# A change to a kernel

A Trainium2 kernel in Tile. Each change is traced through the code before it is run; then its result is given, and at the end why.

## The inputs

From the reference program:

~~~python
D_MODEL = 1024
BATCH = 1
SEQ = 512
DEPTH = 2
HEAD_DIM = 64
ROT_DIM = HEAD_DIM // 4
ROPE_THETA = 500000.0
A_HEADS = (D_MODEL // 2) // (2 * HEAD_DIM)
B_HEADS = (D_MODEL // 2) // HEAD_DIM
KV_LORA = D_MODEL // 4
IDX_HEADS = 4
IDX_DIM = 64
TOPK_MAX = 256
QBLOCK = 128
C_WIDTH = D_MODEL // 2
CONV_W = 3
POOL_WINDOWS = (2, 4, 8, 16)
POOL_WIDTH = D_MODEL // 2
POOL_GROUP = POOL_WIDTH // len(POOL_WINDOWS)
MEM_LEN = 256
X_HEADS = 4
X_HEAD_DIM = D_MODEL // 8
D_FF = 4 * D_MODEL
EPS = 1e-6
N_EVEN = (DEPTH + 1) // 2
N_ODD = DEPTH // 2
EVEN_SPLITS = (A_HEADS * 2 * HEAD_DIM, A_HEADS * 2 * HEAD_DIM, A_HEADS * 2 * HEAD_DIM,
               B_HEADS * HEAD_DIM, KV_LORA, IDX_HEADS * IDX_DIM, IDX_DIM, IDX_HEADS)
EVEN_IN = sum(EVEN_SPLITS)
ODD_SPLITS = (C_WIDTH, C_WIDTH, C_WIDTH, POOL_WIDTH)
ODD_IN = sum(ODD_SPLITS)
DEPTH_2 = 1
MIX_WIDTH = D_MODEL
MLSTM_WIDTH = MIX_WIDTH // 2
ATTN_WIDTH = MIX_WIDTH - MLSTM_WIDTH
MLSTM_HEADS = 4
MLSTM_QKV_BLOCK = 4
def setup_inputs(seed=0):
    out = dict(first_inputs(seed))
    for name, value in second_inputs(seed + 1).items():
        if name != "x":
            out[name + "_2"] = value
    return out
def setup_inputs(seed=0):
    import zlib
    import numpy as np
    out = dict(_drawn_inputs(seed))
    spreads = {}
    factors = {'g_xattn': 8.0,
     'g_mem': 5.953,
     'gq_x': 8.0,
     'gk_x': 8.0,
     'g_kv_b': 5.274,
     'gq_b': 8.0,
     'gk_b': 7.635,
     'g_kidx': 3.253,
     'pool_scale': 3.425,
     'b_ada_2': 6.75,
     'norm1_g_2': 8.0,
     'conv_b_2': 8.0,
     'b_igate_2': 171.256,
     'b_fgate_2': 3.873,
     'mlstm_norm_g_2': 64.0,
     'mlstm_skip_2': 8.0,
     'q_norm_g_2': 8.0,
     'k_norm_g_2': 8.0,
     'rel_bias_2': 8.0,
     'norm2_g_2': 8.0,
     'b_router_2': 22.88}
    for name, (base, spread) in spreads.items():
        noise = np.random.default_rng([zlib.crc32(name.encode()), seed]).standard_normal(out[name].shape)
        drawn = base * np.exp(spread * noise) if base else spread * noise
        out[name] = jnp.asarray(drawn.astype(out[name].dtype))
    for name, factor in factors.items():
        out[name] = (out[name] * factor).astype(out[name].dtype)
    return out
~~~

## The kernel

This version passes the check below. Parts that the changes do not touch are left out, as marked.

~~~python
import math
from collections import deque
from contextlib import ExitStack
import numpy as np
import concourse.bass as bass
import concourse.tile as tile
from concourse import mybir
from concourse._compat import with_exitstack
F32 = mybir.dt.float32
F32R = mybir.dt.float32r
BF16 = mybir.dt.bfloat16
I32 = mybir.dt.int32
# ... lines 13 to 17 left out
D = 1024
S = 512
KT = D // 128
TT = S // 128
# ... lines 22 to 41 left out
class Net:
    def __init__(self, ctx, tc, a, out, stages=STAGES, tap=None):
# ... lines 44 to 52 left out
        self.experts = self.moe() if stages == ["moe"] else iter(())
# ... lines 54 to 68 left out
    def weave(self, main, *others):
        for _ in main:
            for g in others:
                next(g, None)
            self.tick()
    def evac(self, dst, src, scale=None):
# ... lines 75 to 81 left out
        else:
            nc.scalar.activation(dst, src, AF.Copy, scale=1.0 if scale is None else scale)
    def split(self, hi, lo, src, scale=None, eng=None):
        nc = self.nc
        eng = eng or nc.vector
        nc.scalar.activation(hi, src, AF.Copy, scale=1.0 if scale is None else scale)
        h = hi.bitcast(F32)
        if scale is None:
            eng.tensor_tensor(lo, src, h, op=OP.subtract)
        else:
            eng.scalar_tensor_tensor(lo, src, scale, h, op0=OP.mult, op1=OP.subtract)
# ... lines 93 to 97 left out
    def bank(self, shape, name):
        return self.ps.tile(shape, F32, tag="mm", name=name, bufs=6)
    def small(self, shape, tag, bufs=None):
        return self.sm.tile(shape, F32, tag=tag, name=tag, bufs=bufs)
    def wload(self, ap, kt, c):
# ... lines 103 to 112 left out
        self.split(hi, lo, raw, eng=nc.gpsimd if self.lo_pool and self.wflip else nc.vector)
# ... lines 114 to 131 left out
    def proj_tok(self, xh, xl, w, n, done, tiles=TT, kt=KT, group=TT):
# ... lines 133 to 136 left out
        for g in range(0, tiles, group):
            ps = {i: self.bank([128, n], "mm_tok") for i in range(g, min(g + group, tiles))}
            for c, (wh, wl) in enumerate(ws):
                for i, p in ps.items():
                    o = slice(i * 128, (i + 1) * 128)
# ... lines 142 to 146 left out
                yield
    def proj_feat(self, xh, xl, w, m, kt=KT, n=S, order=None):
        order = order or range(kt)
        per = max(1, CH // (kt * 128))
        for c in range(0, m, per):
            g = min(per, m - c)
            wh, wl = self.wload([w[:, c * 128:(c + g) * 128]], kt, g * 128)
            for j in range(g):
                ps = self.bank([128, n], "mm_feat")
                s = slice(j * 128, (j + 1) * 128)
                for k in order:
                    self.mm3(ps, wh[:, k, s], wl[:, k, s], xh[:, k], xl[:, k], k == order[0], k == order[-1])
                yield c + j, ps
# ... lines 160 to 164 left out
    def bcast_rows(self, cols, n=TT):
        nc = self.nc
        dg = self.wk.tile([128, n, 128], F32, tag="ss", name="diag", bufs=1)
        for t in range(n):
            nc.vector.tensor_scalar(dg[:, t], self.ident, cols[:, t:t + 1], None, op0=OP.mult)
        pb = self.bank([128, n * 128], "mm_bc")
# ... lines 171 to 188 left out
    def norm(self, gcol, row=False, src=None, n=S, xh=None, xl=None, even=False):
        src = self.xT if src is None else src
# ... lines 191 to 193 left out
        ss = self.squares(src, n, lambda k: self.split(xh[:, k], xl[:, k], src[:, k], gcol[:, k:k + 1]), even)
        rs, rb = self.rms_cols(ss, n, row)
        return xh, xl, rs, rb
    def rms_cols(self, ss, n, row):
# ... lines 198 to 203 left out
        nc.vector.tensor_scalar(v, pc, 1.0 / D, EPS, op0=OP.mult, op1=OP.add)
# ... lines 205 to 213 left out
    def setup(self):
# ... lines 215 to 225 left out
        self.xT = self.res.tile([128, KT, S], F32, name="xT")
        self.par = cp.tile([128, NCOL], F32, name="par")
        nc.scalar.dma_start(self.par, a["par"])
        for k in range(0, KT, 2):
            nc.sync.dma_start(self.xT[:, k:k + 2], a["xT"][k * 128:(k + 2) * 128].rearrange("(k p) s -> p k s", p=128))
# ... lines 231 to 261 left out
    def add_x(self, m, ps):
        self.nc.vector.tensor_tensor(self.xT[:, m], self.xT[:, m], ps, op=OP.add)
# ... lines 264 to 297 left out
    def rope_gain(self, pool, nm, sin, cos):
# ... lines 299 to 301 left out
        for h in range(2):
            o = slice(8 * h, 8 * h + 8)
# ... lines 304 to 321 left out
    def head_norm(self, dst, ps, nh, e, rs, vec=False):
# ... lines 323 to 326 left out
        if not vec:
            nc.scalar.activation(dst.rearrange("p h e -> p (h e)"), ps, AF.Copy, scale=sc)
# ... lines 329 to 334 left out
    def scores(self, qT, kT, n, mask=None, mask_at=0):
        nc = self.nc
        ps = self.bank([128, n], "at_s")
        nc.tensor.matmul(ps, qT, kT, start=True, stop=True)
        if mask is not None:
            nc.tensor.matmul(ps[:, mask_at:], self.identb, mask, start=False, stop=True, skip_group_check=True)
# ... lines 341 to 353 left out
    def even_mixer(self):
        nc, a = self.nc, self.a
        with ExitStack() as c:
# ... lines 357 to 380 left out
            def ckv(i, ps):
                o = slice(i * 128, (i + 1) * 128)
# ... lines 383 to 392 left out
                nc.scalar.activation(ck.rearrange("p j c -> p (j c)"), ps[:, 0:256], AF.Copy, scale=r[:, 0:1])
                nc.scalar.activation(kk[:, 0], ps[:, 256:320], AF.Copy, scale=r[:, 1:2])
                self.rope(kk[:, 0:1], 1, *tab["g_kidx"], i)
                nc.gpsimd.tensor_copy(kk[:, 1:2], kk[:, 0:1])
                def turn():
                    pt = self.transposes([ck[:, 0], ck[:, 1], kk.rearrange("p h e -> p (h e)")])
                    for j in range(2):
                        self.split(ckT[0][:, j, o], ckT[1][:, j, o], pt[:, j], self.g("g_kv_b")[:, j:j + 1])
                    self.evac(kiT[:, o], pt[:, 2], self.g("g_kidx"))
                self.later(2, turn)
            def qi(i, ps):
                q4 = mp.tile([128, 4, 64], F32, tag="ck", name="q4", bufs=2)
                nc.scalar.activation(q4.rearrange("p h e -> p (h e)"), ps[:, 0:256], AF.Copy, scale=rs[:, i:i + 1])
# ... lines 406 to 417 left out
            def select():
                yield
                isc = [None]
                for i in range(1, TT):
                    n = (i + 1) * 128
                    acc = mp.tile([128, n], F32, name=f"isc{i}")
                    for h in range(4):
                        b = slice(64 * (h % 2), 64 * (h % 2) + 64)
# ... lines 426 to 435 left out
                    yield
                for i in range(1, TT):
                    acc = isc[i]
                    for n in range(16):
# ... lines 440 to 442 left out
                        if n % 2:
                            yield
# ... lines 445 to 463 left out
            def proj_a():
                yield from self.proj_tok(xh, xl, w[:, 0:512], 512, heads(qaT, "gq_a", True))
                self.kaT = mp.tile([128, 4, S], F32, tag="kaT", name="kaT")
                yield from self.proj_tok(xh, xl, w[:, 512:1024], 512, heads(self.kaT, "gk_a", True))
                yield from self.proj_tok(xh, xl, w[:, 1024:1536], 512, values(va, True))
            kbT = mp.tile([128, 4, S], F32, name="kbT")
            vb = mp.tile([128, TT, S], F32, name="vb")
            def proj_b():
                wkv = a["w_kv_up_b"][0]
                yield from self.proj_tok(*ckT, wkv[:, 0:512], 512, heads(kbT, "gk_b", False), kt=2, group=1)
                yield from self.proj_tok(*ckT, wkv[:, 512:1024], 512, values(vb, False), kt=2, group=1)
                self.qbT = mp.tile([128, 4, S], F32, tag="e8", name="qbT")
                yield from self.proj_tok(xh, xl, w[:, 1536:2048], 512, heads(self.qbT, "gq_b", True), group=2)
            def attn_a():
                def norm_a(h, po, r0):
                    oa = self.wk.tile([128, TT, 128], F32, tag="hd", name="oa", bufs=4)
                    nc.scalar.activation(oa, po, AF.Copy)
# ... lines 481 to 490 left out
                    def turn():
                        pt = self.transposes([oa[:, t] for t in range(TT)])
                        self.split(yh[:, h], yl[:, h], pt.rearrange("p t c -> p (t c)"), self.g("g_sub_a"))
                    self.later(3, turn)
                def mix(h, i, po, r0, sums, p):
# ... lines 496 to 503 left out
                    def out():
                        for k in range(i + 1):
                            nc.tensor.matmul(po[:, i], PT[:, k], va[:, k, h * 128:(h + 1) * 128],
                                             start=k == 0, stop=k == i, skip_group_check=True)
                        if i == TT - 1:
                            norm_a(h, po, r0)
                    self.later(1, out)
                kaT = self.kaT
                for h in range(4):
                    po = self.bank([128, TT, 128], "mm_o")
                    r0 = self.small([128, TT], "a_r0")
                    for i in range(TT):
# ... lines 516 to 518 left out
                        for m in range(2):
                            b = slice(64 * m, 64 * m + 64)
                            ps = self.scores(qaT[b, h, i * 128:n], kaT[b, h, 0:n], n, self.caus, i * 128)
                            p.append(self.exp_rows(ps, n, sums[:, m:m + 1]))
                        self.later(1, lambda u=(h, i, po, r0, sums, p): mix(*u))
                        yield
            def attn_b():
                qbT = self.qbT
                for hp in range(4):
                    po = self.bank([128, S], "mm_o")
                    for i in range(TT):
                        n = (i + 1) * 128
                        P = []
                        for m in range(2):
                            b = slice(64 * m, 64 * m + 64)
# ... lines 534 to 536 left out
                        self.later(1, lambda u=(hp, i, po, P): mix_b(*u))
                        yield
            def mix_b(hp, i, po, P):
                n = (i + 1) * 128
                PT = []
                for m, (p, sums) in enumerate(P):
                    rr = self.small([128, 1], "b_r")
                    nc.vector.reciprocal(rr, sums)
                    if m:
                        nc.scalar.activation(p, p, AF.Copy, scale=rr)
# ... lines 547 to 549 left out
                def out():
                    for k in range(i + 1):
                        for m in range(2):
                            e = (2 * hp + m) * 64
                            nc.tensor.matmul(po[64 * m:64 * m + 64, i * 128:n], vb[:, k, e:e + 64], PT[m][:, k],
                                             start=k == 0, stop=k == i, skip_group_check=True)
                    if i == TT - 1:
                        self.split(yh[:, 4 + hp], yl[:, 4 + hp], po)
# ... lines 558 to 561 left out
            yh = self.xs.tile([128, KT, S], F32R, tag="xh", name="yh")
            yl = self.xs.tile([128, KT, S], F32R, tag="xl", name="yl")
            for j, _ in enumerate(pb):
                next(steps, None)
                if j < 8 or j % 2:
                    next(aa, None)
# ... lines 568 to 571 left out
            fill = iter(())
# ... lines 573 to 578 left out
            for m, ps in self.proj_feat(yh, yl, a["w_out_e"][0], KT):
                self.add_x(m, ps)
    def mem_kv(self, l, pool, tags):
# ... lines 582 to 591 left out
        yield
# ... lines 593 to 599 left out
        yield from self.proj_tok(mh, ml, a["wkv_x"][l][:, 0:512], 512, keys, tiles=2)
        yield from self.proj_tok(mh, ml, a["wkv_x"][l][:, 512:1024], 512,
                                 lambda i, ps: self.evac(v[:, i], ps, rs[:, i:i + 1]), tiles=2)
    def cross(self, l):
        nc, a = self.nc, self.a
        with ExitStack() as c:
# ... lines 606 to 613 left out
            fill = iter(())
# ... lines 615 to 618 left out
            yh = mp.tile([128, 4, S], F32R, name="yxh")
            yl = mp.tile([128, 4, S], F32R, name="yxl")
            def attend(i):
                o = slice(i * 128, (i + 1) * 128)
                po = self.bank([128, 4, 128], "mm_o")
                for hp in range(2):
                    ps = self.bank([128, 2, 256], "at_x")
# ... lines 626 to 638 left out
                    def turn(p=p, hp=hp):
                        PT = self.rows_T(p.rearrange("p m k -> p (m k)"), 4)
                        def out():
                            for m in range(2):
                                e = (2 * hp + m) * 128
                                for k in range(2):
                                    nc.tensor.matmul(po[:, 2 * hp + m], v[:, k, e:e + 128], PT[:, 2 * m + k],
                                                     start=k == 0, stop=k == 1, skip_group_check=True)
                            if hp == 1:
                                self.split(yh[:, :, o], yl[:, :, o], po)
# ... lines 649 to 659 left out
            while self.due:
                next(fill, None)
# ... lines 662 to 665 left out
            for m, ps in self.proj_feat(yh, yl, a["wo_x"][l], KT, kt=4):
# ... lines 667 to 669 left out
    def mlp(self, l):
        nc, a = self.nc, self.a
        G = 4
        with self.tc.tile_pool(name=f"mlp{l}", bufs=2) as hp, ExitStack() as c:
            self.lo_pool = False
            fill = iter(())
# ... lines 676 to 678 left out
            for f in range(0, 32, G):
                hh = hp.tile([128, G, S], F32R, tag="hh", name="hh")
                hl = hp.tile([128, G, S], F32R, tag="hl", name="hl")
                for j, ps in self.proj_feat(xh, xl, a["w_up"][l][:, f * 128:(f + G) * 128], G):
# ... lines 683 to 686 left out
                    self.split(hh[:, j], hl[:, j], u)
                for m, ps in self.proj_feat(hh, hl, a["w_down"][l][f * 128:(f + G) * 128], KT, kt=G):
                    self.add_x(m, ps)
                    if m % 2:
                        next(fill, None)
# ... lines 692 to 694 left out
    def odd_mixer(self):
        nc, a = self.nc, self.a
        with self.tc.tile_pool(name="mix1", bufs=2) as mp:
# ... lines 698 to 702 left out
            yh = mp.tile([128, KT, S], F32R, name="yh1", bufs=1)
            yl = mp.tile([128, KT, S], F32R, name="yl1", bufs=1)
# ... lines 705 to 708 left out
            for g in range(4):
# ... lines 710 to 723 left out
                def pooled(g=g, p=p):
                    ps = self.bank([128, S], "mm_p")
                    nc.tensor.matmul(ps, wpool[:, g], p, start=True, stop=True)
                    self.split(yh[:, 4 + g], yl[:, 4 + g], ps, self.g("pool_scale")[:, g:g + 1])
# ... lines 728 to 730 left out
            for c in range(4):
# ... lines 732 to 745 left out
                self.split(yh[:, c], yl[:, c], g2)
            self.drain()
            for m, ps in self.proj_feat(yh, yl, a["w_out_o"][0], KT):
                self.add_x(m, ps)
    def modulation(self, mp):
# ... lines 751 to 757 left out
        for g in range(3):
            ps = self.bank([128, 512], "mm_ada")
            for k in range(KT):
                wt = mp.tile([128, 2048], F32, tag="wada", name="wada", bufs=2)
                nc.sync.dma_start(wt, a["w_ada_2"][0, k * 128:(k + 1) * 128, g * 2048:(g + 1) * 2048])
                for j in range(4):
                    nc.tensor.matmul(ps[32 * j:32 * j + 1], cT[:, k:k + 1], wt[:, j * 512:(j + 1) * 512],
                                     start=k == 0, stop=k == KT - 1, skip_group_check=True,
                                     tile_position=(0, 32 * j))
                yield
# ... lines 768 to 770 left out
            yield
            pm = self.ps.tile([128, 16], F32, tag="tp", name="tp_m")
            for j in range(16):
                nc.tensor.matmul(pm[:, j:j + 1], row[:, j * 128:(j + 1) * 128], self.ones[0:1, 0:1],
                                 start=True, stop=True, skip_group_check=True)
            o = slice(16 * g, 16 * g + 16)
            nc.vector.tensor_tensor(mod[:, o], pm, self.g("b_ada_2")[:, o], op=OP.add)
    def norm_mod(self, gcol, i):
# ... lines 779 to 782 left out
        ss = self.squares(self.xT)
# ... lines 784 to 786 left out
        for k in range(KT):
            t = self.wk.tile([128, S], F32, tag="sq", name="nm")
            nc.scalar.activation(t, self.xT[:, k], AF.Copy, scale=gs[:, k:k + 1])
# ... lines 790 to 794 left out
    def mixer2(self):
# ... lines 796 to 801 left out
        with ExitStack() as c:
# ... lines 803 to 806 left out
            with tc.tile_pool(name="bias", bufs=1) as bp:
# ... lines 808 to 813 left out
                for j in range(2):
                    ps = self.bank([8, 512], "mm_b")
# ... lines 816 to 829 left out
            def part(off, nh, first):
                def done(i, ps):
                    o = slice(i * 128, (i + 1) * 128)
# ... lines 833 to 856 left out
            def tok():
                for c0, n, off, nh, first in ((1424, 384, 0, 6, 6), (1808, 384, 0, 4, 12), (2192, 384, 0, 0, 16)):
                    yield from self.proj_tok(xh, xl, w[:, c0:c0 + n], n, part(off, nh, first))
            self.weave(self.proj_tok(xh, xl, w[:, 1024:1424], 400, part(16, 6, 0)))
            cell = self.mlstm(mp, lp, gt, xm, og)
            prep = iter(lambda: next(cell), False)
            next(prep)
            nc.vector.memset(xm[:, :, 0:2], 0.0)
            nc.vector.memset(xm[:, :, 2 + S:], 0.0)
            for m, ps in self.proj_feat(xh, xl, w[:, 0:1024], 8):
# ... lines 867 to 870 left out
                next(prep, None)
# ... lines 872 to 878 left out
            yh = self.y = self.xs.tile([128, KT, S], F32R, tag="xh", name="yh"), \
                self.xs.tile([128, KT, S], F32R, tag="xl", name="yl")
            self.at = c2.enter_context(tc.tile_pool(name="mix2a", bufs=2))
            dil = self.dilated(qT, kT, v, tbd)
            for n in range(29):
                next(cell)
                if n % 5 in (0, 2, 4):
                    next(dil, None)
# ... lines 887 to 892 left out
            for _ in cell:
                next(proj)
# ... lines 895 to 898 left out
        for r in proj:
            if r:
                m, ps = r
                nc.vector.scalar_tensor_tensor(self.xT[:, m], ps, self.mod[:, 16 + m:17 + m], self.xT[:, m],
                                               op0=OP.mult, op1=OP.add)
                next(self.experts, None)
    def proj_late(self, xh, xl, w, m, early, late, group=4):
# ... lines 906 to 909 left out
        for c in range(m):
            ws[c] = self.wload([w[:, c * 128:(c + 1) * 128]], KT, 128)
            ps[c] = self.bank([128, S], "mm_feat")
            for j in range(0, len(early), 3):
                part(c, early[j:j + 3])
                if c < group:
                    yield None
            if c >= group - 1:
                for d in range(0 if c == group - 1 else c, c + 1):
                    part(d, late)
                    yield d, ps[d]
    def mlstm(self, mp, lp, gt, xm, og):
        nc, a = self.nc, self.a
        E = lp.tile([128, 3, 4, 4], F32, name="E")
        for j, nm in enumerate(("w_q_blk_2", "w_k_blk_2", "w_v_blk_2")):
            nc.scalar.dma_start(E[:, j], a[nm][0].rearrange("(c b) i j -> (b i) c j", c=4))
# ... lines 926 to 957 left out
        yield True
        for j in range(3):
            for h in range(4):
                nc.vector.tensor_tensor(bd[:, j, h].rearrange("p (b j) -> p b j", j=4),
                                        E[:, j, h, None].to_broadcast([128, 32, 4]),
                                        bm[:, :, None].to_broadcast([128, 32, 4]), op=OP.mult)
        yield True
# ... lines 965 to 989 left out
        yield True
# ... lines 991 to 995 left out
        for d in range(2):
            conv(1 + d)
            pb = self.bank([4, S], "mm_rb")
            pa = self.bank([4, S], "mm_ra")
            for t in range(TT):
                o = slice(t * 128, (t + 1) * 128)
                nc.tensor.matmul(pb[:, o], lf[:, d, t], tri[:, d], start=True, stop=True, skip_group_check=True)
                nc.tensor.matmul(pa[:, o], ig[:, d, t], self.ident, start=True, stop=False, skip_group_check=True)
                nc.tensor.matmul(pa[:, o], nlf[:, d, t], tri[:, d], start=False, stop=True, skip_group_check=True)
            for n in range(TT):
                t = n if d == 0 else TT - 1 - n
                o = slice(t * 128, (t + 1) * 128)
                rev = slice(None) if d == 0 else slice(None, None, -1)
# ... lines 1009 to 1013 left out
            yield True
        em = lp.tile([128, 2, TT, 4], F32, name="em")
        def columns():
            pm = self.ps.tile([128, 2, TT, 4], F32, tag="tp", name="tp_m")
            for d in range(2):
                for t in range(TT):
                    nc.tensor.matmul(pm[:, d, t], mr[:, d, t * 128:(t + 1) * 128], self.ident[0:4, 0:4],
                                     start=True, stop=True, skip_group_check=True)
# ... lines 1022 to 1026 left out
        yield True
        vm = lp.tile([128, TT, 4, 129], F32, name="vm")
        nc.vector.memset(vm[:, :, :, 128:129], 1.0)
        for t in range(TT):
            ps = self.bank([128, 4, 128], "mm_v")
# ... lines 1032 to 1035 left out
            yield t < TT - 1
        yh, yl = self.y
        def head(h):
            nm = lp.tile([128, 2, S], F32, tag="nm", name="nmr", bufs=2)
            for d in range(2):
                ps = self.bank([128, S], "mm_nm")
# ... lines 1042 to 1045 left out
            for j, dst, sc in ((0, q, None), (1, k, 128 ** -0.5)):
                ps = self.bank([128, S], "mm_bd")
# ... lines 1048 to 1051 left out
        yield False
        for h in range(4):
# ... lines 1054 to 1057 left out
            def blocks(j, h=h, nm=nm, q=q, k=k, P=P):
                ps = self.bank([128, S], "at_g")
# ... lines 1060 to 1075 left out
            def read(t, h=h, P=P, hm=hm, ss=ss):
                po = self.bank([128, 2, 129], "mm_lo")
                for d in range(2):
                    js = range(t, TT) if d else range(t + 1)
                    for j in js:
                        b = t if d else t + 1
                        nc.tensor.matmul(po[:, d], P[:, j, b * 128:(b + 1) * 128], vm[:, j, h], start=j == js[0],
                                         stop=j == js[-1], skip_group_check=True)
                dn = self.sm.tile([128, 2], F32, tag="ml_d", name="ml_d")
                nc.scalar.activation(dn, po[:, :, 128], AF.Abs)
                nc.vector.tensor_tensor(dn, dn, em[:, :, t, h], op=OP.max)
                nc.vector.reciprocal(dn, dn)
                nc.scalar.activation(hm[:, t], po[:, 0, 0:128], AF.Copy, scale=dn[:, 0:1])
                nc.vector.scalar_tensor_tensor(hm[:, t], po[:, 1, 0:128], dn[:, 1:2], hm[:, t],
# ... lines 1090 to 1092 left out
            def finish(h=h, hm=hm, ss=ss):
# ... lines 1094 to 1097 left out
                def turn():
                    pt = self.transposes([hm[:, t] for t in range(TT)])
                    y = self.wk.tile([128, S], F32, tag="hd", name="ym", bufs=4)
                    nc.scalar.activation(y, xc[:, h], AF.Copy, scale=self.g("mlstm_skip_2")[:, h:h + 1])
# ... lines 1102 to 1104 left out
                    self.split(yh[:, h], yl[:, h], y)
                self.later(2, turn)
            for j in range(TT):
                blocks(j)
                yield False
            if h < 3:
                ready = head(h + 1)
            yield False
            for t in range(TT):
# ... lines 1114 to 1116 left out
                yield False
    def dilated(self, qT, kT, v, tbd):
        nc, at = self.nc, self.at
        yh, yl = self.y
        d = tbd[:]
        tr = {}
        for hp in range(4):
# ... lines 1124 to 1127 left out
            po = self.bank([128, S], "mm_o")
            def out(hp, i, PT, po):
                for k in range(TT):
                    for m in range(2):
                        e = (2 * hp + m) * 64
                        nc.tensor.matmul(po[64 * m:64 * m + 64, i * 128:(i + 1) * 128], v[:, k, e:e + 64], PT[m][:, k],
                                         start=k == 0, stop=k == TT - 1, skip_group_check=True)
                if i == TT - 1:
                    back = lambda y: y.rearrange("p (t c) -> p t c", c=128)[:, :, ::-1]
                    self.split(yh[:, 4 + hp].rearrange("p (t c) -> p t c", c=128),
                               yl[:, 4 + hp].rearrange("p (t c) -> p t c", c=128), back(po))
            def turns(hp, i, p, po):
                PT = [self.rows_T(x, TT) for x in p]
                self.later(1, lambda: out(hp, i, PT, po))
            for i in range(TT):
                o = slice(i * 128, (i + 1) * 128)
                s = slice(384 - i * 128, 896 - i * 128)
# ... lines 1145 to 1147 left out
                for m in range(2):
                    b = slice(64 * m, 64 * m + 64)
                    ps = self.bank([128, S], "at_d")
# ... lines 1151 to 1159 left out
                nc.scalar.activation(p[1], p[1], AF.Copy, scale=rr[:, 1:2])
                self.later(3, lambda u=(hp, i, p, po): turns(*u))
                yield
    def moe(self):
        nc, a, tc, ctx = self.nc, self.a, self.tc, self.ctx
        E, CAP, NW = 16, 64, (11, 1, 3)
        if self.mod is None:
            with tc.tile_pool(name="mod", bufs=1) as p:
                for _ in self.modulation(p):
                    pass
        pool = lambda name, n, **k: ctx.enter_context(tc.tile_pool(name=name, bufs=n, **k))
        mo = pool("moe", 1)
        wpool = [pool("expw", NW[0])]
        sh, sc = self.mod[:, 24:32], self.mod[:, 32:40]
        gs = mo.tile([128, KT], F32, name="gs2")
        nc.vector.scalar_tensor_tensor(gs, sc, 1.0, self.g("norm2_g_2"), op0=OP.add, op1=OP.mult)
        wr = mo.tile([128, KT, E], F32, name="wr_r")
        nc.scalar.dma_start(wr, a["w_router_2"][0].rearrange("(k p) e -> p k e", p=128))
        wg = mo.tile([128, KT, 32], F32, name="wr_g")
        nc.vector.memset(wg, 0.0)
        nc.vector.tensor_tensor(wg[:, :, 0:E], wr, gs[:, :, None].to_broadcast([128, KT, E]), op=OP.mult)
        nc.vector.tensor_tensor(wr, wr, sh[:, :, None].to_broadcast([128, KT, E]), op=OP.mult)
        pb = self.bank([128, KT * E], "mm_rb")
        nc.tensor.matmul(pb, self.ones, wr.rearrange("p k e -> p (k e)"), start=True, stop=True)
        bias = mo.tile([128, E], F32, name="rbias")
        nc.vector.tensor_reduce(bias, pb.rearrange("p (k e) -> p e k", k=KT), axis=AX.X, op=OP.add)
        nc.vector.tensor_tensor(bias, bias, self.r("b_router_2"), op=OP.add)
        io = mo.tile([128, CAP], F32, name="io")
        nc.gpsimd.iota(io, pattern=[[1, CAP]], base=1, channel_multiplier=0, allow_small_or_imprecise_dtypes=True)
        self.log_exp()
        yield
        pl = self.bank([128, S], "mm_r")
        ss = self.wk.tile([128, S], F32, tag="ss", name="ss", bufs=1)
        for k in range(KT):
            self.square(ss, self.xT[:, k], k)
            yield
        for k in range(KT):
            j = k % 4
            nc.tensor.matmul(pl[32 * j:32 * j + 32], wg[:, k], self.xT[:, k], start=k < 4, stop=k >= 4,
                             skip_group_check=True, tile_position=(0, 32 * j))
        rs, _ = self.rms_cols(ss, S, False)
        self.dense.close()
        ep = pool("exp", 2, side="right")
        wpool.append(pool("expwb", NW[1], side="right"))
        early = ctx.enter_context(ExitStack())
        wpool.append(early.enter_context(tc.tile_pool(name="expwc", bufs=NW[2], side="right")))
        raw = ep.tile([128, S], F32, tag="hid", name="lraw")
        nc.vector.tensor_copy(raw, pl)
        pt = self.transposes([raw[:, t * 128:(t + 1) * 128] for t in range(TT)])
        lg = mo.tile([128, TT, E], F32, name="lg")
        nc.vector.tensor_reduce(lg, pt.rearrange("p t (j e) -> p t e j", j=4)[:, :, 0:E], axis=AX.X, op=OP.add)
        nc.vector.tensor_tensor(lg, lg, rs[:, :, None].to_broadcast([128, TT, E]), op=OP.mult)
        nc.vector.tensor_tensor(lg, lg, bias[:, None].to_broadcast([128, TT, E]), op=OP.add)
        mx = mo.tile([128, TT], F32, name="lmx")
        nc.vector.tensor_reduce(mx, lg, axis=AX.X, op=OP.max)
        nc.vector.tensor_tensor(lg, lg, mx[:, :, None].to_broadcast([128, TT, E]), op=OP.subtract)
        nc.scalar.activation(lg, lg, AF.Exp)
        nc.vector.tensor_reduce(mx, lg, axis=AX.X, op=OP.add)
        nc.vector.reciprocal(mx, mx)
        aff = mo.tile([128, TT, E], F32, name="aff")
        nc.vector.tensor_tensor(aff, lg, mx[:, :, None].to_broadcast([128, TT, E]), op=OP.mult)
        pt = self.bank([E, S], "mm_a")
        for t in range(TT):
            nc.tensor.transpose(pt[:, t * 128:(t + 1) * 128], aff[:, t], self.ident)
        wq = ep.tile([128, 2, S], F32, tag="hT", name="wa")
        wa, q = wq[0:E, 0], wq[0:E, 1]
        nc.vector.tensor_copy(wa, pt)
        for _ in range(CAP // 8):
            m8 = self.small([E, 8], "m8")
            nc.vector.max(out=m8, in_=wa)
            nc.vector.match_replace(out=wa, in_to_replace=m8, in_values=wa, imm_value=-1.0)
        nc.vector.tensor_scalar(wa, wa, 0.0, None, op0=OP.is_lt)
        nc.vector.tensor_tensor_scan(q, wa, wa, 0.0, OP.add, OP.max)
        nc.vector.tensor_tensor(q, q, wa, op=OP.mult)
        pt = self.bank([128, TT, E], "mm_k")
        for t in range(TT):
            nc.tensor.transpose(pt[:, t], q[:, t * 128:(t + 1) * 128], self.ident[:E, :E])
        qt = mo.tile([128, TT, E], F32, name="qt")
        nc.vector.tensor_copy(qt, pt)
        hh = self.xs.tile([128, TT, D], F32R, tag="xh", name="hh2")
        hl = self.xs.tile([128, TT, D], F32R, tag="xl", name="hl2")
        for t in range(TT):
            for k in range(0, KT, 4):
                pt = self.transposes([self.xT[:, k + j, t * 128:(t + 1) * 128] for j in range(4)])
                pt = pt.rearrange("p j c -> p (j c)")
                raw = ep.tile([128, 512], F32, tag="hid", name="raw")
                o = slice(k * 128, (k + 4) * 128)
# ... lines 1247 to 1254 stand in the diff
            Gf = G.rearrange("p t e s -> p t (e s)")
            for k in range(KT):
                ps = self.bank([128, 256], "mm_g")
                c1 = slice(k * 128, (k + 1) * 128)
                for t in range(TT):
                    nc.tensor.matmul(ps, hh[:, t, c1], Gf[:, t], start=t == 0, stop=False)
# ... lines 1261 to 1270 stand in the diff
                nc.tensor.matmul(pg, Gf[:, t, sp], aff[:, t, 2 * p:2 * p + 2], start=t == 0, stop=t == TT - 1)
            gate = mo.tile([128, 1], F32, tag="gate", name="gate")
            for h in range(2):
                o = slice(64 * h, 64 * h + 64)
                nc.vector.tensor_copy(gate[o], pg[o, h:h + 1])
# ... lines 1276 to 1296 stand in the diff
                ps = [self.bank([128, 512], "mm_e") for _ in range(2)]
                for k in range(0, KT, 2):
# ... lines 1299 to 1304 stand in the diff
                            nc.tensor.matmul(ps[i][0:64], cur[:, k + j, sl], wg[:, j, s], start=k + j == 0,
                                             stop=k + j == KT - 1, skip_group_check=True)
                            nc.tensor.matmul(ps[i][64:128], cur[:, k + j, sl], wu[:, j, s], start=k + j == 0,
                                             stop=k + j == KT - 1, skip_group_check=True)
                for i in range(2):
                    hid = ep.tile([128, 512], F32, tag="hid", name="hid")
                    nc.scalar.activation(hid[64:128], ps[i][0:64], AF.Silu)
                    nc.vector.tensor_tensor(hid[64:128], hid[64:128], ps[i][64:128], op=OP.mult)
                    pt = self.ps.tile([128, 4, CAP], F32, tag="tp", name="tp_h")
                    for j in range(4):
                        nc.tensor.transpose(pt[:, j], hid[64:128, j * 128:(j + 1) * 128], self.ident[64:128, 64:128])
                    self.evac(hT[:, f // 128 + 4 * i:f // 128 + 4 * i + 4], pt)
            if e == 0:
# ... lines 1318 to 1350 stand in the diff
                      ("mix1", self.odd_mixer), ("xa1", lambda: self.cross(1)), ("mlp1", lambda: self.mlp(1)),
                      ("mix2", self.mixer2), ("moe", lambda: deque(self.experts, 0))):
            if st in self.stages:
                f()
                self.tap("x_" + st, self.xT)
def bucket_table():
    half, exact = 16, 8
    t = np.zeros((33, 1024), np.float32)
    for c in range(1023):
        d = c - 511
        n = abs(d)
        if n < exact:
            b = n
        else:
            r = np.log(np.float32(n) / np.float32(exact)) / np.float32(math.log(1024 / exact))
            b = min(exact + int(np.float32(r) * np.float32(half - exact)), half - 1)
        t[b + (half if d > 0 else 0), c] = 1.0
        m = (n <= 64) + (d % 4 == 0 and n <= 256) + (d % 16 == 0 and n <= 1024)
        t[32, c] = math.log(m) if m else NEG
    return t
CONSTS = {
    "c_ident": np.eye(128, dtype=np.float32),
    "c_inv": np.array([[1.0, 0.1939227432012558, 0.03760603070259094, 0.007292664609849453, 0.0014142135623842478,
                        0.00027424818836152554, 5.3182957344688475e-05, 1.0313385246263351e-05]], np.float32),
    "c_cnt": np.array([[1.0 / min(t + 1, w) for t in range(16)] for w in (2, 4, 8, 16)], np.float32),
    "c_bucket": bucket_table(),
    "c_bd": np.repeat(np.eye(32, dtype=np.float32), 4, axis=0),
}
def layout(inputs):
    f = lambda nm: np.asarray(inputs[nm] if nm in inputs else CONSTS[nm])
    rows = []
    for nm, n in COLS:
        v = f(nm).reshape(-1)
        rows.append(np.concatenate([v, v] if nm in TWICE else [v]).reshape(n, 128))
    out = {
        "par": np.concatenate(rows).T,
        "row": np.concatenate([f(nm).reshape(-1)[:n] for nm, n in ROWS])[None],
        "lam": np.concatenate([f(nm).reshape(-1) for nm in LAM])[None],
        "xT": f("x")[0].T,
        "memT": f("mem")[0].T,
        "pos": f("positions").reshape(TT, 128).T,
    }
    used = {nm for nm, _ in COLS + ROWS} | set(LAM) | {"x", "mem", "positions"}
    out.update((nm, f(nm)) for nm in (*inputs, *CONSTS) if nm not in used)
    return {nm: np.ascontiguousarray(v) for nm, v in out.items()}
@with_exitstack
def tile_net(ctx, tc, a, out, **kw):
    Net(ctx, tc, a, out, **kw).run()
def kernel(**inputs):
    import concourse.bacc as _bacc
    from concourse.bass_utils import run_bass_kernel_spmd as _run
    nc = _bacc.Bacc("TRN2", target_bir_lowering=False, num_devices=1)
    arrays, aps = {}, {}
    for name, x in layout(inputs).items():
        arrays[f"in_{name}_dram"] = x
        aps[name] = nc.dram_tensor(f"in_{name}_dram", x.shape, mybir.dt.from_np(x.dtype), kind="ExternalInput").ap()
    out = nc.dram_tensor("out_0_dram", (D, S), F32, kind="ExternalOutput").ap()
    with tile.TileContext(nc) as tc:
        tile_net(tc, aps, out)
    r = _run(nc, [arrays], core_ids=[0])
    return np.ascontiguousarray(r.results[0]["out_0_dram"].T)[None]
~~~

## The check

Each version is built for the chip and then run in the instruction-level simulator with its race detector on. The run must end, and the outputs must be finite and agree with the reference within bounds. A version can fail by a data race, a semaphore race, a deadlock, NaN or inf, wrong values, a read of memory that it has not written, or a refusal by the build. The simulator fills memory that was never written with NaN and refuses most reads of bytes that still belong to an earlier tile. Tile gives a tile its slot at its first write; tiles of one tag take their slots in the order in which the code first writes them, while other ready work may be reordered; a deadlock over slots is found when the kernel is built.

## Change 1, to the kernel above

~~~diff
--- before.py
+++ after.py
@@ -1247,8 +1247,7 @@
                 nc.scalar.activation(raw, pt, AF.Copy, scale=rs[:, t:t + 1])
                 nc.scalar.activation(hh[:, t, o], pt, AF.Copy, scale=rs[:, t:t + 1])
                 nc.gpsimd.tensor_tensor(hl[:, t, o], raw, hh[:, t, o].bitcast(F32), op=OP.subtract)
-        def gather(b, xg):
-            G = ep.tile([128, TT, 4, CAP], F32R, tag="G", name="G")
+        def gather(b, xg, G):
             for t in range(TT):
                 nc.vector.tensor_tensor(G[:, t], qt[:, t, 4 * b:4 * b + 4, None].to_broadcast([128, 4, CAP]),
                                         io[:, None].to_broadcast([128, 4, CAP]), op=OP.is_equal)
@@ -1261,10 +1260,11 @@
                     nc.tensor.matmul(ps, hl[:, t, c1], Gf[:, t], start=False, stop=t == TT - 1)
                 if k % 2:
                     nc.scalar.activation(xg[:, k], ps, AF.Identity, scale=gs[:, k:k + 1], bias=sh[:, k:k + 1])
+                    yield
                 else:
                     nc.vector.tensor_scalar(xg[:, k], ps, gs[:, k:k + 1], sh[:, k:k + 1], op0=OP.mult, op1=OP.add)
-            return Gf.bitcast(F32)
         def slots(p, Gf):
+            Gf = Gf.rearrange("p t e s -> p t (e s)").bitcast(F32)
             sp = slice(p % 2 * 128, (p % 2 + 1) * 128)
             pg = self.ps.tile([128, 2], F32, tag="tp", name="tp_g")
             for t in range(TT):
@@ -1276,21 +1276,25 @@
             GT = ep2.tile([128, S], F32R, tag="GT", name="GT", bufs=2)
             self.evac(GT, self.transposes([Gf[:, t, sp] for t in range(TT)]).rearrange("p j c -> p (j c)"))
             return gate, GT
-        n = 0
+        count = iter(range(E * 24))
         def weight(ap, rows, cols):
-            nonlocal n
-            m = n if n < sum(NW) else (n - sum(NW)) % sum(NW[:2])
-            n += 1
+            m = next(count)
+            m = m if m < sum(NW) else (m - sum(NW)) % sum(NW[:2])
             pool = wpool[sum(m >= sum(NW[:j]) for j in (1, 2))]
             t = pool.tile([128, rows, cols], F32, tag="w", name="we")
             nc.sync.dma_start(t, ap.rearrange("(k p) f -> p k f", p=128))
             return t
-        xg = ep.tile([128, KT, 256], F32, tag="xg", name="xg", bufs=1)
-        Gf = gather(0, xg)
+        def block(b, pool):
+            nonlocal xg, G, parts
+            xg = pool.tile([128, KT, 256], F32, tag="xg", name="xg", bufs=1)
+            G = ep.tile([128, TT, 4, CAP], F32R, tag="G", name="G")
+            parts = gather(b, xg, G)
+        xg = G = parts = None
+        block(0, ep)
         for e in range(E):
             p, b = e // 2, slice(64 * (e % 2), 64 * (e % 2) + 64)
             if e % 4 == 0:
-                cur, cG = xg, Gf
+                cur, cG = xg, G
             sl = slice(e % 4 * CAP, (e % 4 + 1) * CAP)
             hT = ep.tile([128, 16, CAP], F32, tag="hT", name="hT")
             for f in range(0, 2048, 1024):
@@ -1299,6 +1303,7 @@
                     r = slice(k * 128, (k + 2) * 128)
                     wg = weight(a["w_gate_2"][0, e][r, f:f + 1024], 2, 1024)
                     wu = weight(a["w_up_2"][0, e][r, f:f + 1024], 2, 1024)
+                    next(parts, None)
                     for j in range(2):
                         for i in range(2):
                             s = slice(i * 512, (i + 1) * 512)
@@ -1318,33 +1323,37 @@
                 early.close()
                 ep2 = pool("exp2", 1, side="right")
             if e % 4 == 1 and e < 12:
-                xg = (ep if e == 5 else ep2).tile([128, KT, 256], F32, tag="xg", name="xg", bufs=1)
-                Gf = gather(e // 4 + 1, xg)
+                block(e // 4 + 1, ep if e == 5 else ep2)
             if e % 2 == 0:
                 gate, GT = slots(p, cG)
                 y = ep2.tile([128, D], F32, tag="y", name="y")
-            po = self.bank([128, 512], "mm_d")
-            for f in range(0, 16, 2):
-                wd = weight(a["w_down_2"][0, e][f * 128:(f + 2) * 128], 2, D)
-                for j in range(2):
-                    for i in range(2):
-                        nc.tensor.matmul(po[64 * i:64 * i + 64], hT[:, f + j], wd[:, j, i * 512:(i + 1) * 512],
-                                         start=f + j == 0, stop=f + j == 15, skip_group_check=True)
-            for i in range(2):
-                nc.scalar.activation(y[b, i * 512:(i + 1) * 512], po[64 * i:64 * i + 64], AF.Copy)
-            if e % 2:
-                yh = ep2.tile([128, D], F32R, tag="yh", name="yeh")
-                yl = ep2.tile([128, D], F32R, tag="yl", name="yel")
-                self.split(yh, yl, y, gate)
-                for m in range(KT):
-                    o = slice(m * 128, (m + 1) * 128)
+            cols = [slice(0, D)] if e < E - 1 else [slice(0, D // 2), slice(D // 2, D)]
+            for c in cols:
+                n = c.stop - c.start
+                po = self.bank([128, n // 2], "mm_d")
+                for f in range(0, 16, 2048 // n):
+                    wd = weight(a["w_down_2"][0, e][f * 128:f * 128 + 2048 // n * 128, c], 2048 // n, n)
+                    for j in range(2048 // n):
+                        for i in range(2):
+                            nc.tensor.matmul(po[64 * i:64 * i + 64], hT[:, f + j], wd[:, j, i * n // 2:(i + 1) * n // 2],
+                                             start=f + j == 0, stop=f + j == 15, skip_group_check=True)
+                for i in range(2):
+                    nc.scalar.activation(y[b, c.start + i * n // 2:c.start + (i + 1) * n // 2],
+                                         po[64 * i:64 * i + 64], AF.Copy)
+                if e % 2 == 0:
+                    continue
+                yh = ep2.tile([128, n], F32R, tag="yh", name="yeh")
+                yl = ep2.tile([128, n], F32R, tag="yl", name="yel")
+                self.split(yh, yl, y[:, c], gate)
+                for m in range(c.start // 128, c.stop // 128):
+                    o = slice(m * 128 - c.start, (m + 1) * 128 - c.start)
                     ps = self.bank([128, S], "mm_y")
                     nc.tensor.matmul(ps, yh[:, o], GT, start=True, stop=False)
                     nc.tensor.matmul(ps, yl[:, o], GT, start=False, stop=True)
                     nc.vector.scalar_tensor_tensor(self.xT[:, m], ps, self.mod[:, 40 + m:41 + m], self.xT[:, m],
                                                    op0=OP.mult, op1=OP.add)
                     if e == E - 1:
-                        nc.sync.dma_start(self.out[m * 128:(m + 1) * 128], self.xT[:, m])
+                        (nc.scalar if m % 2 else nc.sync).dma_start(self.out[m * 128:(m + 1) * 128], self.xT[:, m])
     def run(self):
         self.setup()
         for st, f in (("mix0", self.even_mixer), ("xa0", lambda: self.cross(0)), ("mlp0", lambda: self.mlp(0)),
~~~

### Trace

**Step 1. The hunks, in order.**
- H1: `gather(b, xg, G)` takes G as an argument instead of allocating it.
- H2: `gather` becomes a generator with a `yield` after each odd k. `slots` now does the rearrange and bitcast itself.
- H3: `weight` numbers its tiles from `count = iter(range(E * 24))`. `block` allocates xg and G and makes the generator in `parts`. The immediate gather is replaced by `block(0, ep)`.
- H4: `next(parts, None)` runs inside the k loop of the gate/up matmuls, between the weight DMAs and the matmuls.
- H5: `block(...)` replaces the gather at e = 1, 5, 9. The down projection loops over `cols`, two halves for e = 15, with new shapes for the weight tile, `po`, `yh` and `yl`. Output DMAs alternate between the scalar and sync queues.

**Step 2. Names.** `nonlocal xg, G, parts` needs bindings in `moe`; `xg = G = parts = None` supplies them, and it runs before `block(0, ep)`. The parameter `pool` in `block` shadows the lambda only there, so `ep2 = pool("exp2", 1, side="right")` still reaches the lambda. The new local `n` is assigned in the `cols` loop before its uses, and `weight` no longer reads it. The names hold.

**Step 3. Is xg written before the first expert reads it?** At e = 0, `cur, cG = xg, G` takes the tiles of block 0, still unwritten.
- f = 0, k = 0: the first `next` writes all four `G[:, t]`, runs the mm_g groups for k = 0 and 1, writes `xg[:, 0]` on VectorE and `xg[:, 1]` on ScalarE, then yields. The matmuls then read `cur[:, 0]` and `cur[:, 1]`.
- k = 2: `xg[:, 2]` and `xg[:, 3]`, then the reads of 2 and 3.
- k = 6: `xg[:, 6]` and `xg[:, 7]`, then the reads of 6 and 7.
- f = 1024, k = 0: the fifth `next` ends the generator; later ones return None.

Each read follows its write in code, so Tile records the dependence. The `next` stands above `for j in range(2)`, and that placement is what closes the question.

**Step 4. Later blocks.** `block(1, ep2)` is made at e = 1 after that expert's gate/up loop, so its first `next` comes at e = 2, k = 0, and it is exhausted by e = 2, f = 1024, k = 0. Expert 4 then takes `xg` and `G`. Block 2 is made at e = 5, filled at e = 6 and read from e = 8. Block 3 is made at e = 9, filled at e = 10 and read from e = 12. No block is consumed half written. Calls at e = 12 to 15 return None.

**Step 5. Can a fill overwrite a live xg or G?** xg has one slot per pool.
- ep holds blocks 0 and 2. Block 0 is last read at e = 3; block 2 is first written at e = 6.
- ep2 holds blocks 1 and 3. Block 1 is last read at e = 7; block 3 is first written at e = 10.

G has two slots in ep. Block 0 is read by the mm_g groups and by `slots` at e = 0 and 2. Block 1 takes the second slot at e = 2. Block 2 reuses the first at e = 6, after the last read at e = 2. Block 3 reuses the second at e = 10, after the last read at e = 6. `slots(p, cG)` keeps the old block although `block` rebinds `G` at e = 1, because `cG` changes only when `e % 4 == 0`. The slot waits all look backwards.

**Step 6. `slots` on a generator's G.** At e = 0 the call follows the whole gate/up loop, so G is written. `G.rearrange(...)` gives [128, 4, 256], then F32; `Gf[:, t, sp]` is 128 columns, the same view the old return value gave.

**Step 7. PSUM slots.** Tag "mm" has six. At e = 0 the code writes mm_g for k = 0 and 1 first, then the two mm_e tiles, then two mm_g per trip. The mm_e pair stays open for the four k trips, leaving four. Each mm_g is freed by one VectorE or ScalarE evacuation into xg, which waits only on its matmuls and on an xg slot already free by step 5. No evacuation needs a later mm_e, so no cycle forms.

Could an mm_g `start=True` clear the partial sums in an open mm_e group? The PSUM page of the Trainium skill limits the clear to the 2 KiB bank of the output, and PSUM tiles are padded to a bank. Separate banks, separate bits.

**Step 8. Weight count.** Gate/up makes 2 × 4 × 2 = 16 calls. Down makes 8 with n = 1024 (step 2). For e = 15, n = 512: step 4 gives f = 0, 4, 8, 12, four calls per half, 8 in all. Thus 24 × 16 = 384 equals `E * 24`; the iterator is never overrun. The pool rule is unchanged: numbers 0 to 14 run over 11 + 1 + 3, then modulo 12, so nothing after e = 0's first fifteen tiles touches the closed expwc pool.

**Step 9. The split down projection at e = 15.** The weight tile [128, 4, 512] is 8192 bytes a partition, as [128, 2, 1024] is. Rows `f * 128` to `f * 128 + 512` match four k groups. With f = 12, j = 3, f + j = 15 sets stop; f = 0, j = 0 sets start. `i * n // 2` gives 0:256 and 256:512, and `po` is [128, 256]. The two i groups sit on partitions 0–63 and 64–127, different quadrants of one bank, so each start clears only its own.

y columns: the first half writes 0:256 and 256:512, the second 512:768 and 768:1024, on partitions 64–127. Expert 14, with a single column slice, wrote partitions 0–63 in full, so `split(yh, yl, y[:, c], gate)` reads only written bytes. `continue` leaves only the trip of even experts.

`o` for m = 4 to 7 is 0:128 to 384:512, inside [128, 512] yh. The one-slot yh and yl tags make the second split await the first half's matmuls, which precede it; those write mm_y, drained by VectorE. No loop.

**Step 10. Output DMAs.** Odd m leave on ScalarE's queue, even m on sync. Each reads `xT[:, m]` after the VectorE add, ordered by Tile, and writes a distinct 128-row band, so the unordered queues share no bytes. Half two's weight DMAs on sync may sit behind outputs 0 and 2, which need only half one. On ScalarE, the second half's copies may sit behind outputs 1 and 3, which also need only half one.

**Step 11. Space.** xg, G, yh, yl and w keep their per-tag maximum sizes and their pools; nothing grows. hh and hl are read until e = 10, and the printed code makes no later xh or xl tile after them.

**Step 12. Forecast.** No fault was found. The riskiest new access is the read of `cur[:, k + j, sl]` at e = 0, which now follows its producer by one call; `next(parts, None)` directly above the j loop closes it. The version should pass.

Verdict before the run: it passes the check (chance of passing: 94 in 100).

### Result

The version passed the check.

## Why change 1 passed

A near version read memory that it had not written, or went out of bounds:

~~~text
RuntimeError: Attempt to read data for sbuf tensor xg_14099 (id: 2205) accessed memory that's potentially conflicting with
  - ss_13771 (line 1192, id: 2157)
~~~

From that version to this one:

~~~diff
--- before.py
+++ after.py
@@ -1261,7 +1261,7 @@
                 if k % 2:
                     nc.scalar.activation(xg[:, k], ps, AF.Identity, scale=gs[:, k:k + 1], bias=sh[:, k:k + 1])
+                    yield
                 else:
                     nc.vector.tensor_scalar(xg[:, k], ps, gs[:, k:k + 1], sh[:, k:k + 1], op0=OP.mult, op1=OP.add)
-                    yield
         def slots(p, Gf):
             Gf = Gf.rearrange("p t e s -> p t (e s)").bitcast(F32)
~~~

The change breaks most easily where expert 0 reads `cur[:, k + j, sl]` while the generator is still filling the same `xg`. One `next(parts, None)` stands in front of each trip's matmuls, and a trip reads two columns, k and k + 1. So each `next` must write two columns. With `yield` under `if k % 2:`, after the ScalarE write, the first call writes `xg[:, 0]` and `xg[:, 1]`, the second 2 and 3, the fourth 6 and 7.

In the near version the `yield` stood in the `else` branch, after the even column. Its first call stopped with only `xg[:, 0]` written, and the j = 1 matmuls of that trip read `xg[:, 1]`. Every later trip of the first f pass was one column short as well; a fifth call, at the start of the second f pass, would have written column 7.

The message fits: a read of an `xg` tensor met bytes still attributed to `ss`, a tile of an earlier phase. It does not name the column or the instruction; column 1 at k = 0 is the likely one. The deciding rule comes from the code (two columns per trip) and from the stated check, which refuses most reads of bytes that still belong to an earlier tile.

On a chip. No chip run of this version is shown, and a pass in the simulator leaves that open.

The trace in hindsight. The forecast was right. Step 3 decided it: it paired each `next` with the two columns read in that trip. Its closing credit, "that placement is what closes the question", is incomplete: the near version has the same placement of `next` and failed; the `yield` in the odd branch is needed too. Step 12 repeats this with "directly above the j loop closes it".

The counts in steps 4, 8 and 9 hold: 16 + 8 = 24 weights per expert, 384 in all, and the halves' shapes. Step 11's "nothing grows" can be read from the printed tile shapes and pools. The result settles the doubts on slots at the build, and those on the split down projection and the two output queues in the simulator only.

To carry over. When a producer loop becomes a generator stepped inside its consumer's loop, check that the code run up to each `yield` writes every index that the consumer reads before the next step, starting with the first trip.
